# A change to a kernel

A Trainium2 kernel in raw Bass. Each change is traced through the code before it is run; then its result is given, and at the end why.

## The inputs

From the reference program:

~~~python
D_MODEL = 1024
BATCH = 1
SEQ = 256
DEPTH = 2
CHUNK = 64
HG_HEADS = 4
HG_DK = 128
HG_W = HG_HEADS * HG_DK
RET_HEADS = 4
RET_DK = 128
RET_DV = 256
RET_QK = RET_HEADS * RET_DK
RET_V = RET_HEADS * RET_DV
ML_HEADS = 4
ML_DK = 128
ML_DV = 256
ML_QK = ML_HEADS * ML_DK
ML_V = ML_HEADS * ML_DV
CONV_W = 4
D_FF = 4 * D_MODEL
EPS = 1e-6
GATE_CAP = 15.0
ROPE_BASE = 10000.0
N_EVEN = (DEPTH + 1) // 2
N_ODD = DEPTH // 2
EVEN_IN = 4 * HG_W + 2 * RET_QK + 2 * RET_V
EVEN_OUT = HG_W + RET_V
ODD_IN = 2 * ML_QK + 2 * ML_V + 2 * ML_HEADS
DEPTH_2 = 1
DN_HEADS = 4
DN_HEAD_DIM = 128
DN_WIDTH = DN_HEADS * DN_HEAD_DIM
DN_CONV = 4
DN_CHUNK = 64
MB_HEADS = 8
MB_HEAD_DIM = 64
MB_WIDTH = MB_HEADS * MB_HEAD_DIM
MB_BLOCK = 256
MB_TOPK = 3
MB_QCHUNK = 32
N_BRANCH = 2
IN_COLS = 4 * DN_WIDTH + 2 * DN_HEADS + 4 * MB_WIDTH + N_BRANCH * D_MODEL
NORM_EPS = 1e-6
_drawn_inputs = setup_inputs
def setup_inputs(seed=0):
    out = dict(first_inputs(seed))
    for name, value in second_inputs(seed + 1).items():
        if name != "x":
            out[name + "_2"] = value
    return out
def setup_inputs(seed=0):
    import zlib
    import numpy as np
    out = dict(_drawn_inputs(seed))
    spreads = {}
    factors = {'hg_lower_bound': 2.918,
     'od_conv_b': 7.428,
     'g_pre_2': 8.0,
     'g_post_2': 8.0,
     'a_log_2': 5.963,
     'dn_norm_g_2': 8.0}
    for name, (base, spread) in spreads.items():
        noise = np.random.default_rng([zlib.crc32(name.encode()), seed]).standard_normal(out[name].shape)
        drawn = base * np.exp(spread * noise) if base else spread * noise
        out[name] = jnp.asarray(drawn.astype(out[name].dtype))
    for name, factor in factors.items():
        out[name] = (out[name] * factor).astype(out[name].dtype)
    return out
~~~

## The kernel

This version passes the check below. Parts that the changes do not touch are left out, as marked.

~~~python
from contextlib import ExitStack
import numpy as np
import concourse.bass as bass
import concourse.mybir as mybir
from concourse.alu_op_type import AluOpType as ALU
F32 = mybir.dt.float32
F32R = mybir.dt.float32r
BF16 = mybir.dt.bfloat16
ACT = mybir.ActivationFunctionType
AX = mybir.AxisListType.X
P = 128
T = 256
TT = T // P
D = 1024
DC = D // P
EPS = 1e-6
H = 4
# ... lines 18 to 23 left out
def plan_tiles():
# ... lines 25 to 27 left out
            tiles.append((name, "A", w, c0 + 256 * i, 0))
# ... lines 29 to 57 left out
    feature_major("dq", "w_in", 0)
    token_major("dz", "w_in", 1536)
    feature_major("dv", "w_in", 1024)
# ... lines 61 to 74 left out
LAST = {}
# ... lines 76 to 78 left out
    LAST[_t[0]] = _n + 1
# ... lines 80 to 92 left out
def plan_lin():
# ... lines 94 to 105 left out
    g += ["*n2a", "*n2b", "dk", "*dgate", "dq", "*drowg", "*dkn", "dz", "dv", "*dqn", "*dbeta", "*drow", "*dkt", "bq",
# ... lines 107 to 139 left out
    at, out = 0, {}
# ... lines 141 to 147 left out
COLS = [("n0g", 8), ("n0m", 8), ("n1g", 8), ("n1m", 8), ("gpre", 8), ("hlb", 12), ("hgn", 1), ("retn", 2), ("mln", 2),
        ("dnn", 1), ("convw", 32), ("convb", 8), ("convd", 48), ("bshift", 8), ("bscale", 8), ("c", 8),
# ... lines 150 to 157 left out
O_AT = dict(q=0, k=1024, v=2048, og=4096, w=6144, pt=7680, rows=9216, gt=13312, junk=13568, pre=15616, y=0)
S_AT = dict(k=0, q=1024, v=2048, bq=3072, qg=4096, vb=5120, D=6144, at=7168, X=8192, Y=9216, Pm=10240, am=11264,
            qk=13312, z=14336, rows=15360,
            pre=10240,
            sqk=9216, sqq=8192, dia=6144, beta=8192,
# ... lines 163 to 168 left out
def build(nc, weights, cols, rows, const, const_even, masks, x_in, out, stop=None):
    with ExitStack() as ctx:
        def sb(name, shape, dt=F32):
            return ctx.enter_context(nc.sbuf_tensor(name, shape, dt))
        def sem(name):
            return ctx.enter_context(nc.semaphore(name))
# ... lines 175 to 191 left out
        arena = sb("arena", [P, ARENA])
        lin = [ctx.enter_context(nc.psum_tensor(f"lin{i}", [P, 1024], F32)) for i in range(2)]
        acc = ctx.enter_context(nc.psum_tensor("acc", [P, 2048], F32))
        def col(name, i=0, n=1, rows_=P):
            return colbuf[0:rows_, COL[name] + i:COL[name] + i + n]
# ... lines 197 to 216 left out
        act_step = sem("act_step")
        dve_step = sem("dve_step")
        ss_ready = sem("ss_ready")
        ms_ready = sem("ms_ready")
        sd_ready = sem("sd_ready")
        xn_ready = sem("xn_ready")
        ht_hi = sem("ht_hi")
        f_hi_ready = sem("f_hi_ready")
        f_ready = sem("f_ready")
        x_done = sem("x_done")
        c_ready = sem("c_ready")
        wg_hi_ready = sem("wg_hi_ready")
        wg_ready = sem("wg_ready")
        tanh_ready = sem("tanh_ready")
        abs_ready = sem("abs_ready")
# ... lines 232 to 237 stand in the diff
        l2_sq = sem("l2_sq")
        l2_done = sem("l2_done")
        erow_ready = sem("erow_ready")
        kbg_ready = sem("kbg_ready")
        qg_ready = sem("qg_ready")
        at_ready = sem("at_ready")
        am_ready = sem("am_ready")
        p_done = sem("p_done")
        p_copied = sem("p_copied")
        lv_done = sem("lv_done")
        diag_ready = sem("diag_ready")
        cols_done = sem("cols_done")
        cols_read = sem("cols_read")
        half_done = sem("half_done")
        inv_ready = sem("inv_ready")
# ... lines 253 to 279 left out
            def after(s, n=1):
                seen[s.name] = seen.get(s.name, 0) + n
                eng.wait_ge(s, seen[s.name])
            return after
        def filled(eng, name):
            if name in SPECIAL:
                eng.wait_ge(lin_special, SPECIAL[name] + 1)
            else:
                eng.wait_ge(tile_used, ORDINAL[LAST[name]])
        def pair(name):
            return lin[LIN[name] % 2]
        def freed(name):
            return lin_free[LIN[name] % 2]
        def read_out(eng, name):
            eng.wait_ge(freed(name), LIN[name] // 2 + 1)
# ... lines 295 to 307 left out
        def _(sp):
            for t in range(TT):
                sp.dma_start(x[:, t, :], x_in[0, t * P:(t + 1) * P, :]).then_inc(x_loaded[t], 16)
            for n in range(n_tiles):
                if n >= RAW:
                    sp.wait_ge(tile_split, n - RAW + 1)
                sp.dma_start(raw[:, n % RAW, :], weights[n]).then_inc(loaded[n % RAW], 16)
            updates = {"even": 1, "mlp0": 2, "odd": 3, "mlp1": 4, "second": 5, None: 5}[stop]
            for t in range(TT):
                sp.wait_ge(x_done, TT * (updates - 1) + t + 1)
                sp.dma_start(out[0, t * P:(t + 1) * P, :], x[:, t, :]).then_inc(s_out, 16)
            sp.wait_ge(s_out, 16 * TT)
        @block.gpsimd
        def _(pool):
            pool.wait_ge(x_loaded[1], 16)
            pool.dma_start(msk[:, :], masks).then_inc(s_even, 16)
# ... lines 324 to 329 stand in the diff
                            pool.wait_ge(at_ready, 1)
                        if l >= 4:
                            pool.wait_ge(p_done, l - 2)
                        m = msk[:, l * P:(l + 1) * P].bitcast(BF16).rearrange("p (o t) -> p o t", o=1).to_broadcast([P, 8, P])
                        a = S_AT["am"] + (l % 2) * 1024
                        pool.tensor_tensor(arena[:, a:a + 1024].rearrange("p (n t) -> p n t", n=8),
                                           arena[:, S_AT["at"]:S_AT["at"] + 1024].rearrange("p (n t) -> p n t", n=8), m,
                                           ALU.mult).then_inc(am_ready, 1)
                    read_out(pool, "gate")
                elif i > 0:
                    pool.wait_ge(x_done, TT * i)
                pool.dma_start(rowbuf[:, :], rows[i:i + 1, :].to_broadcast([P, D])).then_inc(s_row, 16)
        @block.tensor
        def _(pe):
            after = counter(pe)
            late = []
# ... lines 346 to 353 left out
            def passes(dst, st_hi, st_lo, mv_hi, mv_lo, first, last):
                pe.matmul(dst, st_hi, mv_hi, start=first, stop=False)
                pe.matmul(dst, st_hi, mv_lo, start=False, stop=False)
                return pe.matmul(dst, st_lo, mv_hi, start=False, stop=last)
# ... lines 358 to 403 left out
            def transposes(names, src, first=0):
                for i, name in enumerate(names):
                    open_pair(name)
                    for c in range(4):
                        for t in range(TT):
                            at = c * T + t * P
                            mm = pe.transpose(pair(name)[:, at:at + P], src(first + 4 * i + c, t), ident)
# ... lines 411 to 425 left out
            def chunk(k):
                while late and k >= late[0][0]:
                    read_out(pe, late.pop(0)[1])
                return h_hi[:, k, :], h_lo[:, k, :]
            def head_outputs(dst, width, pt, v):
                for h in range(H):
                    for t in range(TT):
                        at = (t * H + h) * width
                        for s in range(t + 1):
                            mm = pe.matmul(dst[:, at:at + width], pt(h, s, t), v(h, s), start=(s == 0), stop=(s == t))
# ... lines 436 to 454 left out
            def level_scores(l):
# ... lines 456 to 462 left out
                if l == 0:
                    read_out(pe, "hq")
# ... lines 465 to 494 left out
            read_out(pe, "hi")
# ... lines 496 to 512 left out
            read_out(pe, "rv0")
            read_out(pe, "rv1")
# ... lines 515 to 538 left out
            def gate_rows(name, source, gt):
                open_pair(name)
                read_out(pe, source)
# ... lines 542 to 571 left out
            after(silu_ready, 2)
# ... lines 573 to 580 left out
            read_out(pe, "mv0")
            read_out(pe, "mv1")
# ... lines 583 to 607 left out
            def at(name, n=P, off=0):
                return arena[:, S_AT[name] + off:S_AT[name] + off + n]
            def srow(i):
                return row(i, S_AT["rows"])
            def fill(name, half):
                (project_feature_major if name in ("dk", "dq", "dv", "bq", "bk") else project_token_major)(name, (half,))
            def sum_squares(src):
                after(l2_sq)
                for i in range(8):
                    mm = pe.matmul(acc[:, i:i + 1], at(src, P, i * P), ones[:, 0:1], start=True, stop=True)
# ... lines 618 to 627 left out
            fill("dq", 0)
            gate_rows("drowg", "dgate", S_AT["gt"])
            sum_squares("sqk")
            fill("dq", 1)
            inverse_lengths("dkn")
            project_token_major("dz")
            fill("dv", 0)
            after(cols_read)
            sum_squares("sqq")
            fill("dv", 1)
# ... lines 638 to 640 left out
            to_columns((7, 8, 4, 3, 0), S_AT["rows"])
            to_all_partitions("dbeta", 0, base=S_AT["rows"])
            to_all_partitions("drow", 7, base=S_AT["rows"])
# ... lines 644 to 650 left out
            def head_transposes(name, src):
                open_pair(name)
                for t in range(TT):
                    for h in range(H):
                        i = t * H + h
                        mm = pe.transpose(pair(name)[:, i * P:(i + 1) * P], at(src, P, h * T + t * P), ident)
# ... lines 657 to 659 left out
            to_all_partitions("deg", 3, P, P, base=S_AT["rows"])
            fill("bq", 1)
            after(silu_ready, 3)
# ... lines 663 to 697 left out
            read_out(pe, "dvt")
# ... lines 699 to 724 left out
            read_out(pe, "bq")
            read_out(pe, "bk")
            for g in range(2):
                if g == 1:
                    after(bs_ready)
                for i in range(4):
                    h = 4 * g + i
                    p0 = 64 * (h % 2)
                    q, k = (arena[p0:p0 + 64, S_AT[n] + (h // 2) * T:S_AT[n] + (h // 2 + 1) * T] for n in ("bq", "bk"))
# ... lines 734 to 737 left out
            read_out(pe, "dyt")
# ... lines 739 to 747 left out
            for g in range(3):
                read_out(pe, f"bt{g}")
            read_out(pe, "bv")
# ... lines 751 to 763 left out
            read_out(pe, "byt")
# ... lines 765 to 784 left out
        def _(act):
            after = counter(act)
            steps = [0]
            split_next = [0]
            def link(ins):
                steps[0] += 1
                ins.then_inc(act_step, 1)
                act.wait_ge(act_step, steps[0])
            def split_until(n):
                for j in range(split_next[0], min(n, n_tiles)):
                    if is_ada(j):
                        continue
                    o = ORDINAL[j]
                    act.wait_ge(loaded[j % RAW], 16 * (j // RAW + 1))
                    if o >= SPLIT:
                        act.wait_ge(tile_used, o - SPLIT + 1)
                    act.copy(w_hi[:, o % SPLIT, :], raw[:, j % RAW, :]).then_inc(hi_done, 1)
                split_next[0] = max(split_next[0], min(n, n_tiles))
            def ahead(name):
                split_until(past(name, 2))
# ... lines 805 to 811 left out
            def squares_in(t):
                act.activation(arena[:, 4096 + t * D:4096 + (t + 1) * D], x[:, t, :], ACT.Square,
                               accum_out=stat[:, t:t + 1]).then_inc(ss_ready, 1)
                tile_root(t)
            def residual(name, then_norm=True):
                split_until(LAST[name] + 1)
                for t in range(TT):
                    accumulated(act, name, t)
                    act.activation(arena[:, 4096 + t * D:4096 + (t + 1) * D], acc[:, t * D:(t + 1) * D], ACT.Square,
# ... lines 821 to 825 left out
            def to_h(names, gain, bias=None, dst=h_hi, first=0):
                for i, name in enumerate(names):
                    filled(act, name)
                    for c in range(4):
                        k = first + 4 * i + c
                        ins = act.activation(dst[:, k, :], pair(name)[:, c * T:(c + 1) * T], ACT.Identity,
                                             scale=gain(k), bias=0.0 if bias is None else bias(k))
                        if c % 2 == 1:
                            ins.then_inc(ht_hi, 1)
            def head_squares(width, junk):
                for i in range(TT * H):
                    ins = act.activation(arena[:, junk + i * width:junk + (i + 1) * width], acc[:, i * width:(i + 1) * width], ACT.Square,
# ... lines 838 to 841 left out
            def mlp(l):
                for i in range(8):
                    ahead(f"up{l}_{i}")
                    name = f"up{l}_{i}"
                    filled(act, name)
# ... lines 847 to 849 left out
                    act.activation(r, pair(name)[:, :], ACT.Relu).then_inc(freed(name), 1)
                    read_out(act, name)
                    if i >= 2:
                        act.wait_ge(tile_used, ORDINAL[LAST[f"down{l}_{i - 2}"]])
                    act.activation(f_hi[:, i % 2, :, :], r.rearrange("p (c t) -> p c t", c=4), ACT.Square).then_inc(f_hi_ready, 1)
                    if i < 7:
                        split_until(past(f"up{l}_{i}", 3))
# ... lines 857 to 862 left out
            split_until(1)
            act.wait_ge(s_small, 32)
            to_h(["n0a", "n0b"], lambda k: col("n0g", k))
            after(diff_ready)
            act.activation(stat[:, 72:84], stat[:, 60:72], ACT.Exp).then_inc(decay_ready, 1)
            ahead("hf")
            filled(act, "hf")
            act.activation(ev("Z0"), pair("hf")[:, :], ACT.Sigmoid).then_inc(freed("hf"), 1)
            ahead("hq")
            filled(act, "hq")
            act.activation(ev("qs"), pair("hq")[:, :], ACT.Silu).then_inc(freed("hq"), 1)
            after(f_gate_ready)
            act.activation(ev("D"), ev("Z0"), ACT.Ln).then_inc(logf_ready, 1)
            ahead("hi")
            filled(act, "hi")
            act.copy(ev("vhg"), pair("hi")[:, :]).then_inc(freed("hi"), 1)
# ... lines 879 to 881 left out
            def swap_halves(name):
                ahead(name)
                filled(act, name)
# ... lines 885 to 888 left out
            def copy_out(name, dst, func=ACT.Copy):
                ahead(name)
                filled(act, name)
                act.activation(dst.rearrange("p (t c) -> p t c", t=TT) if len(dst.shape) == 2 else dst,
                               pair(name)[:, :].rearrange("p (t c) -> p t c", t=TT), func).then_inc(freed(name), 1)
# ... lines 894 to 900 left out
            copy_out("rv0", half_of("rv", 0))
            level_exp()
            copy_out("rv1", half_of("rv", 1))
            level_exp()
            act.wait_ge(rope_ready, 2)
            copy_out("hg", ev("ghg"), ACT.Silu)
            level_exp()
            copy_out("rg0", half_of("gret", 0), ACT.Silu)
# ... lines 909 to 912 left out
            split_until(LAST["rg1"] + 1)
            def y_gain(k):
                return col("hgn") if k < 4 else col("retn", k % 2)
            to_h(["y0a"], y_gain)
            after(o_done)
            head_squares(256, E_AT["junk"])
            copy_out("rg1", half_of("gret", 1), ACT.Silu)
            to_h(["y0b"], y_gain, first=4)
            split_until(LAST["rg1"] + 3)
            to_h(["y0c"], y_gain, first=8)
            residual("ev_out", stages("mlp0"))
            if not stages("mlp0"):
                return
            act.activation(stat[:, 48:56], col("c", 0, 8), ACT.Silu).then_inc(c_ready, 1)
            to_h(["n0c", "n0d"], lambda k: col("n0m", k))
            mlp(0)
            residual("down0_7", stages("odd"))
            if not stages("odd"):
                return
            def gate_weights(name):
# ... lines 933 to 940 stand in the diff
                ins.then_inc(silu_ready, 1)
            def odd_half(name, j):
                return arena[:, O_AT[name]:O_AT[name] + 2048].rearrange("p (t c) -> p t c", t=TT)[:, :, j * 512:(j + 1) * 512]
            gate_weights("wg1")
            to_h(["n1a", "n1b"], lambda k: col("n1g", k))
            ahead("mq")
            copy_out("mq", arena[:, O_AT["pre"]:O_AT["pre"] + 1024])
            conv_silu(O_AT["q"], ("convb", 0))
            copy_out("mk", arena[:, O_AT["pre"] + 1024:O_AT["pre"] + 2048])
            filled(act, "mrowg")
            after(tanh_ready)
            act.activation(row(0), pair("mrowg")[0:H, 0:T], ACT.Tanh, scale=1 / 15.0, bias=stat[0:H, 60:61])
            act.activation(row(1), pair("mrowg")[0:H, T:2 * T], ACT.Tanh, scale=1 / 15.0,
                           bias=stat[0:H, 61:62]).then_inc(freed("mrowg"), 1)
            after(abs_ready)
            act.activation(row(3), row(2), ACT.Exp, scale=-1.0).then_inc(exp_ready, 1)
            split_until(LAST["mk"] + 3)
            copy_out("mv0", odd_half("v", 0))
            conv_silu(O_AT["k"], ("convb", 4))
            split_until(LAST["mv0"] + 3)
            act.wait_ge(cols_read, 1)
            act.activation(stat[:, 72:80], stat[:, 64:72], ACT.Exp).then_inc(exp_ready, 1)
            copy_out("mv1", odd_half("v", 1))
            after(w_diff_ready)
            w = arena[:, O_AT["w"]:O_AT["w"] + 1536]
            act.activation(w, w, ACT.Exp, scale=-1.0).then_inc(w_exp_ready, 1)
            split_until(LAST["mv1"] + 3)
            copy_out("mo0", odd_half("og", 0), ACT.Sigmoid)
            after(o_done)
            head_squares(256, O_AT["junk"])
            split_until(LAST["mo1"] + 1)
            to_h(["y1a"], lambda k: col("mln", k % 2))
            copy_out("mo1", odd_half("og", 1), ACT.Sigmoid)
            split_until(LAST["mo1"] + 3)
            to_h(["y1b"], lambda k: col("mln", k % 2), first=4)
# ... lines 976 to 978 left out
            to_h(["n1c", "n1d"], lambda k: col("n1m", k))
# ... lines 980 to 983 left out
            def at(name, n=1024, off=0):
                return arena[:, S_AT[name] + off:S_AT[name] + off + n]
            def srow(i):
                return row(i, S_AT["rows"])
            def root_lengths():
                after(ms_ready)
                act.activation(stat[:, 32:40], stat[:, 16:24], ACT.Sqrt).then_inc(sd_ready, 1)
            gate_weights("wg2")
            to_h(["n2a", "n2b"], lambda k: ada_col[:, 8 + k:9 + k], lambda k: ada_col[:, k:k + 1])
            copy_out("dk", at("pre"))
            conv_silu(S_AT["k"])
            act.wait_ge(silu_ready, 3)
            act.activation(at("sqk"), at("k"), ACT.Square).then_inc(l2_sq, 1)
            split_until(LAST["dk"] + 3)
            filled(act, "drowg")
            act.activation(srow(0), pair("drowg")[0:H, 0:T], ACT.Sigmoid)
# ... lines 1000 to 1017 stand in the diff
            filled(act, "dbeta")
            act.copy(at("beta"), pair("dbeta")[:, :]).then_inc(freed("dbeta"), 1)
# ... lines 1020 to 1026 stand in the diff
            for i in range(8):
                ins = act.activation(at("vb", P, i * P), pair("dvt")[:, i * P:(i + 1) * P], ACT.Copy, scale=stat[:, 128 + i:129 + i])
            ins.then_inc(freed("dvt"), 1)
            split_until(LAST["bq"] + 3)
            after(p_done)
            act.copy(at("X"), acc[:, 0:1024]).then_inc(inv_ready, 1)
            evac = {2: "bk", 4: "bv", 6: "bz"}
            for l in range(2, 8):
                split_until(LAST["bq"] + 2 + l)
                after(p_done)
                act.copy(at("Pm"), acc[:, 0:1024]).then_inc(p_copied, 1)
                if l in evac:
                    copy_out(evac[l], at(evac[l]), ACT.Silu if l == 6 else ACT.Copy)
            copy_out("gd0", at("sig_gd0"), ACT.Sigmoid)
            after(u_done)
            act.activation(at("wt", 512), acc[:, 512:1024], ACT.Copy, scale=-1.0).then_inc(wt_ready, 1)
# ... lines 1043 to 1045 left out
            head_squares(128, S_AT["vb"])
            split_until(LAST["gd0"] + 3)
            copy_out("gd1", at("sig_gd1"), ACT.Sigmoid)
            to_h(["dyt"], lambda k: col("dnn"), dst=f_hi[:, 1, :, :])
            after(mx_ready)
            for h in range(8):
                for t in range(TT):
                    s = at("s", P * (t + 1), h * 384 + t * P)
                    i = t * 8 + h
                    ins = act.activation(s, s, ACT.Exp, bias=stat[:, 16 + i:17 + i], accum_out=stat[:, 32 + i:33 + i])
            ins.then_inc(be_ready, 1)
            ahead("dn_out")
            for g in range(3):
                filled(act, f"bt{g}")
                act.copy(at("pt", 1024, g * 1024), pair(f"bt{g}")[:, :]).then_inc(freed(f"bt{g}"), 1)
            split_until(LAST["dn_out"] + 3)
            copy_out("gm0", at("sig_gm0"), ACT.Sigmoid)
            to_h(["byt"], lambda k: 1.0, dst=f_hi[:, 0, :, :])
            copy_out("gm1", at("sig_gm1"), ACT.Sigmoid)
            to_h(["y2a", "y2b"], lambda k: 1.0)
            ahead("mb_out")
            residual("out", False)
        @block.vector
        def _(dve):
            after = counter(dve)
            steps = [0]
            split_next = [0]
            def link(ins):
                steps[0] += 1
                ins.then_inc(dve_step, 1)
                dve.wait_ge(dve_step, steps[0])
            def split_until(n):
                for j in range(split_next[0], min(n, n_tiles)):
                    r = raw[:, j % RAW, :]
                    if is_ada(j):
                        i, part = int(TILES[j][0][3:]), TILES[j][4] // 512
                        dve.wait_ge(loaded[j % RAW], 16 * (j // RAW + 1))
                        if i >= 2 and part == 0:
                            dve.wait_ge(lin_special, SPECIAL[f"ada{i - 2}"] + 1)
                        a = ada_acc[:, i % 2, :]
                        for k in range(4):
                            w = r[:, k * 512:(k + 1) * 512]
                            ck = stat[:, 48 + 4 * part + k:49 + 4 * part + k]
                            if part == 0 and k == 0:
                                link(dve.tensor_scalar(a, w, ck, None, ALU.mult))
                            elif k < 3:
                                link(dve.scalar_tensor_tensor(a, w, ck, a, ALU.mult, ALU.add))
                            else:
                                dve.scalar_tensor_tensor(a, w, ck, a, ALU.mult, ALU.add).then_inc(tile_split, 1)
                                dve.wait_ge(tile_split, j + 1)
                        continue
                    o = ORDINAL[j]
                    dve.wait_ge(hi_done, o + 1)
                    dve.tensor_tensor(w_lo[:, o % SPLIT, :], r, w_hi[:, o % SPLIT, :].bitcast(F32),
                                      ALU.subtract).then_inc(tile_split, 1)
                split_next[0] = max(split_next[0], min(n, n_tiles))
            def ahead(name):
                split_until(past(name, 2))
            def root(n, width):
                after(ss_ready)
                dve.tensor_scalar(stat[:, 16:16 + n], stat[:, 0:n], 1.0 / width, EPS, ALU.mult, ALU.add).then_inc(ms_ready, 1)
                after(sd_ready)
                link(dve.reciprocal(stat[:, 0:n], stat[:, 32:32 + n]))
            def tile_root(t, meanwhile=lambda: None):
                after(ss_ready)
                dve.tensor_scalar(stat[:, 16 + t:17 + t], stat[:, t:t + 1], 1.0 / D, EPS, ALU.mult, ALU.add).then_inc(ms_ready, 1)
# ... lines 1112 to 1117 left out
            def to_h(names, gain, bias=None, dst=(h_hi, h_lo), first=0):
                for i, name in enumerate(names):
                    for c in range(4):
# ... lines 1121 to 1123 left out
                        src = pair(name)[:, c * T:(c + 1) * T]
                        hi = dst[0][:, k, :].bitcast(F32)
                        lo = dst[1][:, k, :]
                        if bias is None:
                            ins = dve.scalar_tensor_tensor(lo, src, gain(k), hi, ALU.mult, ALU.subtract)
                        else:
                            tmp = arena[:, 4096 + k * T:4096 + (k + 1) * T]
                            link(dve.tensor_scalar(tmp, src, gain(k), bias(k), ALU.mult, ALU.add))
                            ins = dve.tensor_tensor(lo, tmp, hi, ALU.subtract)
                    ins.then_inc(freed(name), 1)
            def residual(name, then_norm=True, row=None):
                split_until(LAST[name] + 1)
# ... lines 1136 to 1138 left out
                for t in range(TT):
# ... lines 1140 to 1142 left out
                    dve.scalar_tensor_tensor(x[:, t, :], gained, stat[:, t:t + 1], x[:, t, :], ALU.mult, ALU.add).then_inc(x_done, 1)
# ... lines 1144 to 1148 left out
            split_until(1)
            to_h(["n0a", "n0b"], lambda k: col("n0g", k))
            hl = col("hlb", 0, 12).rearrange("p (r h) -> p r h", r=3)
# ... lines 1152 to 1157 left out
            link(dve.tensor_tensor(stat[:, 84:88], stat[:, 72:76], stat[:, 76:80], ALU.add))
            link(dve.tensor_tensor(stat[:, 84:88], stat[:, 84:88], stat[:, 80:84], ALU.add))
            link(dve.reciprocal(stat[:, 84:88], stat[:, 84:88]))
            link(dve.tensor_tensor(stat[:, 84:88], stat[:, 72:76], stat[:, 84:88], ALU.mult))
            link(dve.tensor_scalar(stat[:, 60:64], stat[:, 84:88], -1.0, 1.0, ALU.mult, ALU.add))
            ahead("hf")
            dve.wait_ge(freed("hf"), LIN["hf"] // 2 + 1)
            for h in range(H):
                ins = dve.tensor_scalar(ev("Z0", T, h * T), ev("Z0", T, h * T), stat[:, 60 + h:61 + h], stat[:, 84 + h:85 + h],
                                        ALU.mult, ALU.add)
            ins.then_inc(f_gate_ready, 1)
            dve.wait_ge(f_gate_ready, 1)
            dve.tensor_scalar(ev("k"), ev("Z0"), -1.0, 1.0, ALU.mult, ALU.add).then_inc(z_ready, 1)
            link(dve.memset(ev("scd"), 0.0))
            dve.wait_ge(s_const, 16)
            ahead("hq")
            after(logf_ready)
            for h in range(H):
                ins = dve.tensor_tensor_scan(ev("b", T, h * T), const_of("reset"), ev("D", T, h * T), 0.0, ALU.mult, ALU.add)
            link(ins)
            def diffs(l):
# ... lines 1179 to 1195 left out
                else:
                    link(dve.tensor_tensor(d[:, :, 0, :], end(0), b[:, :, 0, :], ALU.subtract))
                    dve.tensor_tensor(d[:, :, 0, :], d[:, :, 0, :], end(1), ALU.add)
                    dve.tensor_tensor(d[:, :, 1, :], end(1), b[:, :, 1, :], ALU.subtract)
                    dve.tensor_copy(d[:, :, 2, :], b[:, :, 2, :])
                    ins = dve.tensor_tensor(d[:, :, 3, :], b[:, :, 3, :], end(2), ALU.add)
# ... lines 1202 to 1211 left out
            def keep(l):
# ... lines 1213 to 1217 left out
                dst = ev("scd").rearrange("p (n t) -> p n t", n=8)
                src = acc[:, a:a + 1024].rearrange("p (n t) -> p n t", n=8)
                msk_l = msk[:, l * P:(l + 1) * P].rearrange("p (o t) -> p o t", o=1).to_broadcast([P, 8, P])
                dve.copy_predicated(dst, msk_l, src).then_inc(level_free, 1)
# ... lines 1222 to 1224 left out
            read_out(dve, "hq")
            def rope(name, dst):
                ahead(name)
                after(swap_ready)
                for j in range(2):
                    s = slice(j * 512, (j + 1) * 512)
                    dve.tensor_tensor(ev(dst)[:, s], pair(name)[:, s], ev_const("cos"), ALU.mult)
                    ins = dve.tensor_tensor(ev("ghg")[:, s], ev("ghg")[:, s], ev_const("sin"), ALU.mult)
                    if j == 1:
                        ins.then_inc(freed(name), 1)
                dve.wait_ge(freed(name), LIN[name] // 2 + 1)
                dve.tensor_tensor(ev(dst), ev(dst), ev("ghg"), ALU.add).then_inc(rope_ready, 1)
            ahead("hi")
# ... lines 1238 to 1245 left out
            for l, name in ((3, "rv0"), (4, "rv1"), (5, "hg"), (6, "rg0")):
# ... lines 1247 to 1249 left out
                ahead(name)
# ... lines 1251 to 1256 left out
            def scaled_heads(width, dst, heads, gate=None):
                for t in range(TT):
                    for h in heads:
                        i = t * H + h
                        src = acc[:, i * width:(i + 1) * width]
                        if gate is None:
                            ins = dve.tensor_scalar(dst(t, h), src, stat[:, i:i + 1], None, ALU.mult)
                        else:
                            ins = dve.scalar_tensor_tensor(dst(t, h), src, stat[:, i:i + 1], gate(t, h), ALU.mult, ALU.mult)
# ... lines 1266 to 1269 left out
            read_out(dve, "hg")
            scaled_heads(128, lambda t, h: ev("y", P, t * 1536 + h * P), range(H),
                         lambda t, h: ev("ghg", P, t * 512 + h * P)).then_inc(o_used, 1)
            split_until(LAST["rg1"] + 1)
# ... lines 1274 to 1279 left out
            def y_gain(k):
                return col("hgn") if k < 4 else col("retn", k % 2)
# ... lines 1282 to 1286 left out
            read_out(dve, "rg0")
            scaled_heads(256, y_ret, (0, 1), lambda t, h: ev("gret", 256, t * 1024 + h * 256)).then_inc(o_used, 1)
            ahead("rg1")
            read_out(dve, "rg1")
# ... lines 1291 to 1294 left out
            split_until(LAST["rg1"] + 3)
# ... lines 1296 to 1299 left out
            def mlp(l):
                for i in range(8):
                    ahead(f"up{l}_{i}")
                    if i > 1 and ada_summed(l, i - 2):
                        ada_columns(int(ada_summed(l, i - 2)[3:]))
                    read_out(dve, f"up{l}_{i}")
# ... lines 1306 to 1311 left out
            def ada_columns(i):
                filled(dve, f"ada{i}")
                p = pair(f"ada{i}")[:, 0:4]
                if i < 2:
                    dve.tensor_tensor(ada_col[:, 4 * i:4 * i + 4], p, col("bshift", 4 * i, 4), ALU.add).then_inc(freed(f"ada{i}"), 1)
                else:
                    j = 4 * (i - 2)
                    dst = ada_col[:, 8 + j:12 + j]
                    dve.tensor_tensor(dst, p, col("bscale", j, 4), ALU.add).then_inc(freed(f"ada{i}"), 1)
                    read_out(dve, f"ada{i}")
                    link(dve.tensor_scalar(dst, dst, 1.0, None, ALU.add))
                    dve.tensor_tensor(dst, dst, col("gpre", j, 4), ALU.mult)
            to_h(["n0c", "n0d"], lambda k: col("n0m", k))
# ... lines 1325 to 1329 left out
            def gate_weights(name):
                after(wg_hi_ready)
                dve.tensor_tensor(wg_lo[:, :], col(name, 0, 64), wg_hi[:, :].bitcast(F32), ALU.subtract).then_inc(wg_ready, 1)
            def row(i, base=O_AT["rows"]):
                return arena[0:H, base + i * T:base + (i + 1) * T]
            def conv(name, pre, dst, weight, chunk, taps=4):
                read_out(dve, name)
                for j in reversed(range(taps)):
                    o = taps - 1 - j
                    for b in range(4):
                        src = arena[:, pre + b * T:pre + (b + 1) * T - o]
                        d = arena[:, dst + b * T + o:dst + (b + 1) * T]
                        w = col(weight, (chunk + b) * taps + j)
                        if o == 0:
                            ins = dve.tensor_scalar(d, src, w, None, ALU.mult)
                        else:
                            ins = dve.scalar_tensor_tensor(d, src, w, d, ALU.mult, ALU.add)
                    if j > 0:
                        link(ins)
                ins.then_inc(conv_ready, 1)
            def log1p_exp(src, mag, e, z, z2, dst):
                dve.scalar_tensor_tensor(mag, src, -1.0, src, ALU.mult, ALU.max).then_inc(abs_ready, 1)
                after(exp_ready)
                link(dve.tensor_scalar(z2, e, 2.0, None, ALU.add))
# ... lines 1354 to 1356 left out
                link(dve.tensor_scalar(dst, z2, 1.0 / 17, None, ALU.mult))
                for i in range(7, 0, -1):
                    link(dve.scalar_tensor_tensor(dst, dst, 1.0 / (2 * i + 1), z2, ALU.add, ALU.mult))
                link(dve.scalar_tensor_tensor(dst, dst, 1.0, z, ALU.add, ALU.mult))
                link(dve.tensor_scalar(z2, src, 0.0, None, ALU.max))
                link(dve.scalar_tensor_tensor(dst, dst, 2.0, z2, ALU.mult, ALU.add))
            gate_weights("wg1")
            dve.tensor_scalar(stat[0:H, 60:62], col("gateb", 0, 2, H), 1 / 15.0, None, ALU.mult).then_inc(tanh_ready, 1)
            to_h(["n1a", "n1b"], lambda k: col("n1g", k))
            ahead("mq")
            filled(dve, "mgate")
            dve.tensor_copy(arena[:, O_AT["gt"]:O_AT["gt"] + 16], pair("mgate")[:, 0:16]).then_inc(freed("mgate"), 1)
            conv("mq", O_AT["pre"], O_AT["q"], "convw", 0)
            ahead("mk")
            read_out(dve, "mrowg")
            link(dve.tensor_scalar(row(1), row(1), -15.0, None, ALU.mult))
            log1p_exp(row(1), row(2), row(3), row(4), row(5), row(6))
            split_until(LAST["mk"] + 3)
            link(dve.tensor_scalar(row(6), row(6), -1.0, None, ALU.mult))
            link(dve.memset(row(10), 1.0))
            link(dve.tensor_tensor_scan(row(11), row(10), row(6), 0.0, ALU.mult, ALU.add))
            link(dve.scalar_tensor_tensor(row(7), row(0), 15.0, row(11), ALU.mult, ALU.subtract))
            link(dve.tensor_tensor_scan(row(8), row(10), row(7), 0.0, ALU.mult, ALU.max))
            link(dve.tensor_tensor(row(9), row(11), row(8), ALU.add))
            dve.tensor_scalar(row(9), row(9), -1.0, None, ALU.mult).then_inc(rows_ready, 1)
            ahead("mv0")
            conv("mk", O_AT["pre"] + 1024, O_AT["k"], "convw", 4)
            split_until(LAST["mv0"] + 3)
# ... lines 1385 to 1387 left out
            ahead("mv1")
            filled(dve, "mrow")
            w3 = arena[:, O_AT["w"]:O_AT["w"] + 1536].rearrange("p (h t) -> p h t", h=H)
            for h in range(H):
                src = pair("mrow")[:, h * T:(h + 1) * T]
                dve.tensor_scalar(w3[:, h, 0:T], src, stat[:, 56 + h:57 + h], 0.0, ALU.subtract, ALU.max)
                ins = dve.tensor_scalar(w3[:, h, T:T + P], src[:, P:T], stat[:, 60 + h:61 + h], 0.0, ALU.subtract, ALU.max)
            ins.then_inc(freed("mrow"), 1)
            read_out(dve, "mrow")
            dve.engine_nop().then_inc(w_diff_ready, 1)
            split_until(LAST["mv1"] + 3)
# ... lines 1399 to 1404 left out
            ahead("mo0")
            filled(dve, "mden")
            after(exp_ready)
            dve.tensor_copy(stat[:, 80:88], pair("mden")[:, 0:8]).then_inc(freed("mden"), 1)
            read_out(dve, "mden")
# ... lines 1410 to 1415 left out
            dve.tensor_scalar(stat[:, 16:24], stat[:, 16:24], 1.0 / 256, EPS, ALU.mult, ALU.add).then_inc(ms_ready, 1)
# ... lines 1417 to 1422 left out
            read_out(dve, "mo0")
            scaled_heads(256, y_odd, (0, 1),
                         lambda t, h: arena[:, O_AT["og"] + t * D + h * 256:O_AT["og"] + t * D + (h + 1) * 256]).then_inc(o_used, 1)
            split_until(LAST["mo1"] + 1)
            to_h(["y1a"], lambda k: col("mln", k % 2))
            ahead("mo1")
            read_out(dve, "mo1")
            y_last = half(arena[:, 0:2 * D], 1)
            dve.tensor_tensor(y_last, y_last, half(arena[:, O_AT["og"]:O_AT["og"] + 2 * D], 1), ALU.mult).then_inc(o_used, 1)
            split_until(LAST["mo1"] + 3)
            to_h(["y1b"], lambda k: col("mln", k % 2), first=4)
# ... lines 1434 to 1436 left out
            to_h(["n1c", "n1d"], lambda k: col("n1m", k))
# ... lines 1438 to 1441 left out
            def at(name, n=1024, off=0):
                return arena[:, S_AT[name] + off:S_AT[name] + off + n]
            def srow(i):
                return row(i, S_AT["rows"])
            gate_weights("wg2")
            to_h(["n2a", "n2b"], lambda k: ada_col[:, 8 + k:9 + k], lambda k: ada_col[:, k:k + 1])
            ahead("dk")
            filled(dve, "dgate")
            dve.tensor_copy(at("gt", 16), pair("dgate")[:, 0:16]).then_inc(freed("dgate"), 1)
            conv("dk", S_AT["pre"], S_AT["k"], "convd", 4)
            split_until(LAST["dk"] + 3)
            def over_blocks(m):
                return m.rearrange("p (o t) -> p o t", o=1).to_broadcast([P, 8, P])
            def lengths(reads):
                after(cols_done)
                dve.tensor_scalar(stat[:, 16:24], acc[:, 0:8], EPS, None, ALU.add).then_inc(cols_read, 1)
                dve.wait_ge(cols_read, reads)
                dve.engine_nop().then_inc(ms_ready, 1)
                after(sd_ready)
                link(dve.reciprocal(stat[:, 0:8], stat[:, 32:40]))
                r8 = stat[:, 0:8].rearrange("p (n o) -> p n o", o=1).to_broadcast([P, 8, P])
                dve.tensor_tensor(at("dia").rearrange("p (n t) -> p n t", n=8), over_blocks(ident), r8, ALU.mult).then_inc(diag_ready, 1)
            def normalised(name, dst, scale):
                filled(dve, name)
                dve.scalar_tensor_tensor(at(dst), at(dst), scale, pair(name)[:, :], ALU.mult, ALU.mult).then_inc(freed(name), 1)
# ... lines 1467 to 1475 stand in the diff
            def end(a):
                return g[:, :, a, 63:64].to_broadcast([H, TT, 64])
            dve.tensor_tensor(less[:, :, 0, :], g[:, :, 0, :], end(0), ALU.subtract)
            dve.tensor_copy(less[:, :, 1, :], g[:, :, 1, :])
            dve.tensor_copy(whole[:, :, 0, :], g[:, :, 0, :])
            link(dve.tensor_tensor(whole[:, :, 1, :], g[:, :, 1, :], end(0), ALU.add))
# ... lines 1482 to 1491 stand in the diff
            after(cols_done)
            dve.tensor_copy(stat[:, 96:136], acc[:, 0:40]).then_inc(cols_read, 1)
            dve.wait_ge(cols_read, 4)
            link(dve.tensor_tensor(stat[:, 136:140], stat[:, 124:128], stat[:, 132:136], ALU.mult))
            normalised("dqn", "q", 128 ** -0.5)
            filled(dve, "drow")
            for h in range(H):
                for t in range(TT):
                    for a in range(2):
                        c = h * T + t * P + a * 64
                        j = 96 + (a * TT + t) * H + h
                        ins = dve.tensor_scalar(at("D", 64, c), pair("drow")[:, c:c + 64], stat[:, j:j + 1], 0.0, ALU.subtract, ALU.min)
            ins.then_inc(freed("drow"), 1)
            read_out(dve, "drow")
            dve.engine_nop().then_inc(w_diff_ready, 1)
            filled(dve, "dkt")
            for h in range(H):
                i = H + h
                dve.tensor_scalar(at("kbg", P, h * P), pair("dkt")[:, i * P:(i + 1) * P], stat[:, 136 + h:137 + h], None, ALU.mult)
                ins = dve.tensor_scalar(at("ke", P, h * P), pair("dkt")[:, h * P:(h + 1) * P], stat[:, 112 + h:113 + h], None, ALU.mult)
# ... lines 1512 to 1518 stand in the diff
            dve.tensor_tensor(at("qg", 512).rearrange("p (h t) -> p h t", h=H), q3,
                              pair("deg")[:, 0:512].rearrange("p (h t) -> p h t", h=H), ALU.mult).then_inc(freed("deg"), 1)
            read_out(dve, "deg")
            dve.engine_nop().then_inc(qg_ready, 1)
            after(w_exp_ready)
            d8 = at("D").rearrange("p (n t) -> p n t", n=8)
            link(dve.tensor_tensor(d8, d8, over_blocks(const_of("causal")[:, 0:P]), ALU.mult))
            read_out(dve, "dbeta")
            link(dve.tensor_tensor(at("at"), at("D"), at("beta"), ALU.mult))
            after(sc_done)
            dve.tensor_tensor(at("qk"), at("D"), acc[:, 1024:2048], ALU.mult)
            dve.tensor_tensor(at("at"), at("at"), acc[:, 0:1024], ALU.mult).then_inc(at_ready, 1)
            dve.wait_ge(at_ready, 1)
            y8, a8 = (at(n).rearrange("p (n t) -> p n t", n=8) for n in ("Y", "at"))
            link(dve.tensor_tensor(y8, a8, over_blocks(msk[:, P:2 * P].bitcast(BF16)), ALU.mult))
            dve.tensor_tensor(y8, over_blocks(ident), y8, ALU.subtract).then_inc(inv_ready, 1)
            ahead("bq")
            split_until(LAST["bq"] + 3)
            for l in range(2, 8):
                split_until(LAST["bq"] + 2 + l)
# ... lines 1539 to 1546 left out
            ahead("gd0")
            after(u_done)
            dve.tensor_copy(at("v1", 512), acc[:, 1536:2048]).then_inc(v_ready, 1)
            filled(dve, "gate")
            after(s_row, 16)
            dve.tensor_tensor(at("grow"), pair("gate")[:, :], rowbuf[:, :], ALU.add).then_inc(freed("gate"), 1)
# ... lines 1553 to 1555 left out
            split_until(LAST["gd0"] + 3)
            ahead("gd1")
            to_h(["dyt"], lambda k: col("dnn"), dst=(f_hi[:, 1, :, :], f_lo[:, 1, :, :]))
            blk = const_of("block").rearrange("p (o t) -> p o t", o=1).to_broadcast([P, 4, 384])
            for g in range(2):
                after(bs_done)
                dve.scalar_tensor_tensor(at("s", 1536, g * 1536).rearrange("p (h t) -> p h t", h=4), sc[:, :, 0:384], 64 ** -0.5,
                                         blk, ALU.mult, ALU.add).then_inc(bs_ready, 1)
# ... lines 1564 to 1568 left out
            def gated(i, gate):
                read_out(dve, gate)
# ... lines 1571 to 1574 left out
                else:
                    own = acc[:, i * 1024:(i + 1) * 1024].rearrange("p (t c) -> p t c", t=TT)
                    link(dve.tensor_tensor(sig, own, sig, ALU.mult))
                    dve.tensor_tensor(mix, mix, sig, ALU.add).then_inc(mix_ready, 1)
            ahead("dn_out")
# ... lines 1580 to 1582 left out
            split_until(LAST["dn_out"] + 3)
            filled(dve, "by")
# ... lines 1585 to 1587 left out
            dve.tensor_tensor(y16, pair("by")[:, :].rearrange("p (n d) -> p n d", d=64), inv, ALU.mult).then_inc(freed("by"), 1)
            read_out(dve, "by")
            read_out(dve, "bz")
            dve.tensor_tensor(at("ymb"), at("ymb"), at("bz"), ALU.mult).then_inc(o_used, 1)
            ahead("gm0")
            to_h(["byt"], lambda k: 1.0, dst=(f_hi[:, 0, :, :], f_lo[:, 0, :, :]))
            ahead("gm1")
# ... lines 1595 to 1601 left out
            ahead("mb_out")
            residual("out", False, at("grow"))
def _host_layout(i):
# ... lines 1605 to 1638 left out
    put("convd", np.stack([chunks(r) for r in np.asarray(i["conv_w_2"][0])], 2).reshape(P, -1))
# ... lines 1640 to 1662 left out
~~~

## The check

Each version is built for the chip and then run in the instruction-level simulator with its race detector on. The run must end, and the outputs must be finite and agree with the reference within bounds. A version can fail by a data race, a semaphore race, a deadlock, NaN or inf, wrong values, a read of memory that it has not written, or a refusal by the build. The simulator fills memory that was never written with NaN and refuses most reads of bytes that still belong to an earlier tile.

## Change 1, to the kernel above

~~~diff
--- before.py
+++ after.py
@@ -232,6 +232,8 @@
         exp_ready = sem("exp_ready")
         rows_ready = sem("rows_ready")
         conv_ready = sem("conv_ready")
+        v_conv = sem("v_conv")
+        pool_step = sem("pool_step")
         silu_ready = sem("silu_ready")
         w_diff_ready = sem("w_diff_ready")
         w_exp_ready = sem("w_exp_ready")
@@ -324,6 +326,23 @@
             pool.dma_start(arena[:, E_AT["even"]:E_AT["even"] + CE_W], const_even).then_inc(s_even, 16)
             for i in range({"even": 1, "mlp0": 2, "odd": 3, "mlp1": 4}.get(stop, 6)):
                 if i == 5:
+                    read_out(pool, "dv")
+                    steps = 0
+                    for j in reversed(range(4)):
+                        o = 3 - j
+                        for b in range(4):
+                            src = arena[:, S_AT["pre"] + 2048 + b * T:S_AT["pre"] + 2048 + (b + 1) * T - o]
+                            d = arena[:, S_AT["v"] + b * T + o:S_AT["v"] + (b + 1) * T]
+                            w = col("convd", (8 + b) * 4 + j)
+                            if o == 0:
+                                ins = pool.tensor_scalar(d, src, w, None, ALU.mult)
+                            else:
+                                ins = pool.scalar_tensor_tensor(d, src, w, d, ALU.mult, ALU.add)
+                        if j > 0:
+                            steps += 1
+                            ins.then_inc(pool_step, 1)
+                            pool.wait_ge(pool_step, steps)
+                    ins.then_inc(v_conv, 1)
                     pool.wait_ge(s_even, 32)
                     for l in range(2, 8):
                         if l == 2:
@@ -933,8 +952,8 @@
                 act.copy(wg_hi[:, :], col(name, 0, 64)).then_inc(wg_hi_ready, 1)
             def row(i, base=O_AT["rows"]):
                 return arena[0:H, base + i * T:base + (i + 1) * T]
-            def conv_silu(dst, bias=None):
-                after(conv_ready)
+            def conv_silu(dst, bias=None, done=conv_ready):
+                after(done)
                 for b in range(4):
                     d = arena[:, dst + b * T:dst + (b + 1) * T]
                     ins = act.activation(d, d, ACT.Silu, bias=0.0 if bias is None else col(bias[0], bias[1] + b))
@@ -1000,18 +1019,18 @@
             act.activation(srow(1), pair("drowg")[0:H, T:2 * T], ACT.Identity, bias=col("dtb", 0, 1, H)).then_inc(freed("drowg"), 1)
             root_lengths()
             copy_out("dq", at("pre", 1024, 1024))
+            split_until(LAST["dq"] + 3)
+            conv_silu(S_AT["q"])
+            act.wait_ge(silu_ready, 4)
+            act.activation(at("sqq"), at("q"), ACT.Square).then_inc(l2_sq, 1)
             after(abs_ready)
             act.activation(stat[0:H, 60:61], col("alog", 0, 1, H), ACT.Exp)
             act.activation(srow(3), srow(2), ACT.Exp, scale=-1.0).then_inc(exp_ready, 1)
-            split_until(LAST["dq"] + 3)
+            copy_out("dz", at("z"), ACT.Silu)
             act.wait_ge(rows_ready, 2)
             act.wait_ge(exp_ready, 3)
             act.activation(srow(3), srow(9), ACT.Exp)
             act.activation(srow(4), srow(2), ACT.Exp).then_inc(erow_ready, 1)
-            copy_out("dz", at("z"), ACT.Silu)
-            conv_silu(S_AT["q"])
-            act.wait_ge(silu_ready, 4)
-            act.activation(at("sqq"), at("q"), ACT.Square).then_inc(l2_sq, 1)
             split_until(LAST["dz"] + 3)
             root_lengths()
             copy_out("dv", at("pre", 1024, 2048))
@@ -1020,7 +1039,7 @@
             after(w_diff_ready)
             act.activation(at("D"), at("D"), ACT.Exp).then_inc(w_exp_ready, 1)
             split_until(LAST["dv"] + 3)
-            conv_silu(S_AT["v"])
+            conv_silu(S_AT["v"], done=v_conv)
             copy_out("bq", at("bq"))
             act.wait_ge(cols_read, 4)
             filled(act, "dvt")
@@ -1467,9 +1486,13 @@
                 read_out(dve, name)
                 dve.engine_nop().then_inc(l2_done, 1)
             lengths(2)
+            ahead("dq")
+            conv("dq", S_AT["pre"] + 1024, S_AT["q"], "convd", 0)
+            normalised("dkn", "k", 1.0)
+            split_until(LAST["dq"] + 3)
             read_out(dve, "drowg")
             log1p_exp(srow(1), srow(2), srow(3), srow(4), srow(5), srow(6))
-            ahead("dq")
+            ahead("dz")
             link(dve.tensor_scalar(srow(1), srow(6), stat[0:H, 60:61], -1.0, ALU.mult, ALU.mult))
             link(dve.tensor_tensor_scan(srow(7), const_of("reset", H), srow(1), 0.0, ALU.mult, ALU.add))
             g, less, whole, rest = (srow(i).rearrange("p (t a m) -> p t a m", t=TT, a=2) for i in (7, 8, 9, 2))
@@ -1482,10 +1505,6 @@
             for a in range(2):
                 ins = dve.tensor_tensor(rest[:, :, a, :], end(1), less[:, :, a, :], ALU.subtract)
             ins.then_inc(rows_ready, 1)
-            normalised("dkn", "k", 1.0)
-            split_until(LAST["dq"] + 3)
-            conv("dq", S_AT["pre"] + 1024, S_AT["q"], "convd", 0)
-            ahead("dz")
             split_until(LAST["dz"] + 3)
             lengths(3)
             ahead("dv")
@@ -1512,7 +1531,6 @@
             ins.then_inc(freed("dkt"), 1)
             read_out(dve, "dkt")
             dve.engine_nop().then_inc(kbg_ready, 1)
-            conv("dv", S_AT["pre"] + 2048, S_AT["v"], "convd", 8)
             split_until(LAST["dv"] + 3)
             filled(dve, "deg")
             q3 = at("q").rearrange("p (h t) -> p h t", h=H)[:, :, P:T]
~~~

### Trace

1. The diff in order:
 - Two new semaphores, `v_conv` and `pool_step`.
 - Pool, `i == 5`: the four-tap convolution of dv. It reads arena 12288..13311 (`pre` 10240 + 2048) and `col("convd", ...)`, and writes arena 2048..3071 (`v`). It increments `pool_step` three times and `v_conv` once.
 - `conv_silu` gains `done=conv_ready`.
 - ACT: q's silu and square (`q` 1024, `sqq` 8192) move before the `abs_ready` exps; `copy_out("dz")` moves before the `rows_ready` wait.
 - ACT: v's silu now waits on `v_conv`.
 - DVE: `conv("dq")`, `normalised("dkn")` and `split_until(LAST["dq"] + 3)` move before `log1p_exp`; `ahead("dz")` follows `log1p_exp`.
 - DVE: the same three lines and `ahead("dz")` leave their old place; `conv("dv")` goes.

2. Pool loop by hand. j=3, o=0: four `tensor_scalar` over 256 columns. b=0 reads 12288..12543 and writes 2048..2303 with convd column (8+0)*4+3 = 35. Then `pool_step` reaches 1 and is waited for at 1. j=2, o=1: b=0 reads 12288..12542, writes 2049..2303, column 34; step 2. j=1, o=2: step 3. j=0, o=3: b=3 reads 13056..13308, writes 2819..3071, column 44; `v_conv` reaches 1. The largest column is 11*4+3 = 47, inside `("convd", 48)`. The removed DVE `conv` has the same slices, weights and tap order, so the values agree in fp32.

3. Does Pool read a tap's accumulator before it is complete? Each tap touches one block once, and the next tap follows `pool.wait_ge(pool_step, steps)`. The increment sits on b=3 only. The Trainium skill's GPSIMD page warns that cores are not held together between Pool instructions, but core k serves the same 16 partitions of each and takes its share of N+1 after its share of N. The b=3 completion needs all eight cores, so b=0..2 are complete in every core. No operand crosses partitions. The same argument covers `v_conv` for the final tap. Closed.

4. Who writes the inputs? `copy_out("dv", at("pre", 1024, 2048))` writes 12288..13311 and increments `freed("dv")`; Pool's `read_out(pool, "dv")` waits for exactly that use. PE opens the next use of that pair only after it is freed, so a foreign increment cannot fill the count first. The convd columns live in `colbuf`; ACT passed `act.wait_ge(s_small, 32)` long before that copy, which orders them for Pool by way of ACT. The lines that issue the column load are left out.

5. Operand legality. All operands are fp32 SBUF on partitions 0..127; none is PSUM, which Pool could not touch. `w` is a [P, 1] slice, the other scalar is absent. Pool already runs `tensor_tensor`. `tensor_scalar` and `scalar_tensor_tensor` on Pool are new, and the Trainium skill does not say whether the latter is accepted there. This cannot be closed from print and remains a risk, not a finding.

6. Is `v` written too early? The old conv followed `kbg` and `ke`; now Pool may write 2048..3071 while DVE writes those. Their offsets are in left-out lines. Had either overlapped 2048..3071, the old conv, which ran after them and before their PE use, would have overwritten them. Printed neighbours are k 0..1023, q 1024..2047 and bq from 3072. The odd stage's v and y there were consumed before the n2 normalisation. The overlap is excluded.

7. Is the dv pre region overwritten while Pool reads it? `am` is 11264 + (l%2)*1024, so l=3 writes 12288..13311. That writer is Pool itself, after the taps, with no Pool wait on `v_conv` in between; on the chip each core reads its own partitions in the earlier instruction first. The l=2 write at 11264..12287 overlies dq's pre; its conv on DVE precedes `at_ready`. DVE's `qk` starts at 13312, just past the region. No conflict with other engines; Pool's own overwrite at l=3 has no wait on the last taps and stays open.

8. Can Pool's new waits starve anything? `read_out(pool, "dv")` needs ACT's dv copy, which depends on no Pool output of i=5. Afterwards Pool reaches `s_even` 32 and `at_ready`. `at_ready` comes from DVE, which no longer waits on conv dv. ACT waits for `v_conv` once, and only then gives PE `silu_ready` 5. No path returns to Pool before `v_conv`.

9. Semaphore counts. silu: q and k of the odd stage 1 and 2, then second-stage k 3, q 4, v 5. ACT's `wait_ge(silu_ready, 4)` still follows q, and PE's `after(silu_ready, 2)` plus 3 gives 5. `conv_ready` now gets 4 increments (mq, mk, dk, dq) and ACT waits 4 times. `exp_ready` still reaches 3 before `wait_ge(exp_ready, 3)`; `rows_ready` reaches 2 as before; `l2_sq` is sqk then sqq.

10. Deadlock on the reordered stretch. Count tiles relative to dk, two per name, taking `past(name, 2)` as two beyond (its lines are left out): dk 2, dq 4, dz 6, dv 8.
 - DVE `lengths(2)` needs `cols_done` for sqk; PE needs only tile 3 and `l2_sq`. ACT `root_lengths` answers `ms_ready`.
 - ACT `copy_out("dq")` splits hi to 6, then waits for tile 4, whose lo part DVE made in `ahead("dk")`. DVE `ahead("dq")` takes lo to 6, then conv dq waits for that copy.
 - ACT splits to 7 before waiting for `conv_ready`. DVE conv dq increments it without needing tile 7.
 - DVE `normalised("dkn")` needs PE's dkn: `diag_ready` was given in `lengths(2)`, and dq's pair is freed. DVE then splits to 7, and hi 7 is already issued.

11. Further: DVE `log1p_exp` gives `abs_ready`. ACT, past sqq, answers `exp_ready`. DVE `ahead("dz")` asks for hi 8; ACT issues it in `copy_out("dz")` before waiting for tile 6, whose lo exists since `ahead("dq")`. Does ACT's dz copy wait on rows? No: PE's dz follows dkn, and its pair held drowg, freed earlier. DVE then gives `rows_ready`; ACT gives `erow_ready` and splits to 9, where DVE also goes. PE has dv half 0 from lo 7, and sqq is ready. The chain goes forward. SPLIT's value is left out, but ACT's hi 7 is asked after tile 4 was used, as before.

12. Data in the moved blocks. DVE writes q at 1024..2047 after reading pre 11264..12287, filled by ACT's dq copy. ACT's square writes 8192..9215, whose next tenant `beta` comes later on ACT; PE reads sqq after `l2_sq`, before dbeta. z takes 14336..15359, and rows begin at 15360, so the early dz copy is disjoint from live rows. `normalised("dkn")` rewrites k after sqk was read. `lengths(3)` rewrites `dia` after `filled(dve, "dkn")`, so PE has read the old one. The alog exponent in stat 60 is still made before `exp_ready` and used after it.

13. Weighing. No miscount or cycle is found in the printed lines, and no race but Pool's own overwrite at l=3, which stays open. The riskiest new access is Pool's write of `v` followed by ACT's silu in place, closed by `conv_silu(S_AT["v"], done=v_conv)`. What remains is that overwrite, whether `scalar_tensor_tensor` builds on Pool, and the left-out offsets and tile helpers. The forecast is a pass, with a build refusal as the main alternative.

Verdict before the run: it passes the check (chance of passing: 81 in 100).

### Result

The version was refused by the build.

~~~text
ValueError: I-376: Engine Pool is invalid for TensorScalarPtr instruction. Must be DVE. A scalar_tensor_tensor runs only on the Vector engine (DVE), and the compiler refuses the program. Use nc.vector.scalar_tensor_tensor
  line 1678, in kernel: build(nc, out=out, **aps)
  line 322, in build: @block.gpsimd
  line 340, in _: ins = pool.scalar_tensor_tensor(d, src, w, d, ALU.mult, ALU.add)
~~~

## Trying a fix

Step 5 named this risk and left it open. The message says that Pool cannot run `scalar_tensor_tensor`, which is for DVE only. Line 340 is the `else` branch of the Pool convolution that change 1 added, reached at j=2, o=1, b=0; the four `tensor_scalar` calls at j=3 got past the builder. No other Pool line uses the refused call. This repair keeps the taps on Pool and forms each as a product, a completion wait and an add, so it needs scratch. Columns 11264..12287, dq's `pre`, serve: ACT waits for dq's `conv_ready` before it frees dv, and the next printed writer is Pool's own `am` at l=2. Columns from 13312 would not do, since DVE writes `qk` there without waiting for this convolution.

~~~diff
--- before.py
+++ after.py
@@ -338,5 +338,9 @@
                                 ins = pool.tensor_scalar(d, src, w, None, ALU.mult)
                             else:
-                                ins = pool.scalar_tensor_tensor(d, src, w, d, ALU.mult, ALU.add)
+                                tmp = arena[:, S_AT["am"] + b * T:S_AT["am"] + (b + 1) * T - o]
+                                steps += 1
+                                pool.tensor_scalar(tmp, src, w, None, ALU.mult).then_inc(pool_step, 1)
+                                pool.wait_ge(pool_step, steps)
+                                ins = pool.tensor_tensor(d, tmp, d, ALU.add)
                         if j > 0:
                             steps += 1
@@ -344,4 +348,5 @@
                             pool.wait_ge(pool_step, steps)
                     ins.then_inc(v_conv, 1)
+                    pool.wait_ge(v_conv, 1)
                     pool.wait_ge(s_even, 32)
                     for l in range(2, 8):
~~~

Pool now issues only `tensor_scalar`, which passed the builder at j=3, and `tensor_tensor`, which it already ran. `pool_step` ends at 15: three tap steps and twelve products, each waited for. The wait on `v_conv` completes the last scratch read before `am` overwrites it and closes no cycle. What remains is a later check on Pool's `tensor_scalar` with a column operand, a left-out tenant of 11264..12287, or a fault in the reordering that the refusal hid. Chance of passing: 83 in 100.

The patched version passed the check.

The pass confirms that Pool builds `tensor_scalar` and `tensor_tensor` here, and that the scratch raised no race; it was not run on a chip. The patch cures the fault and keeps the taps on Pool. It gives up the multiply and add in one instruction, and no run tested the `v_conv` wait alone.

## Why change 1 failed

The deciding rule is an engine rule and comes from the message: a `scalar_tensor_tensor` runs only on the Vector engine. Before the change these taps were made by `conv("dv", S_AT["pre"] + 2048, S_AT["v"], "convd", 8)` on DVE, which accepts the call. Moving them to Pool removed that protection. Offsets, semaphores and data play no part in the refusal.

On a chip. The build refuses this version, so no program exists and nothing reaches a chip.

The trace in hindsight. Step 5 went wrong. It quoted no line and wrote that the operation on Pool "cannot be closed from print and remains a risk, not a finding"; step 13 then ranked it below a pass. It checked dtype, memory and partitions, and left open whether the engine takes the instruction. The printed code gave a warning: every other `scalar_tensor_tensor` shown is called on `dve`, while Pool's one printed compute call before the change is `tensor_tensor`. That pattern is no proof, but the builder's engine rule decides the case at the printed call. A chance of 81 was too high for a new engine and instruction pair left open.

Step 6 has a smaller error: it places the odd stage's "v and y" at 2048..3071. Only v starts at 2048; y is `arena[:, 0:2 * D]`, which is 0..2047. Its claim that the old conv ran before PE's use of `kbg` and `ke` is not shown either: `kbg_ready` was given before `conv("dv", ...)`, and PE's use stands in left-out lines, as do the two offsets. Step 8 says that DVE "no longer waits on conv dv" before `at_ready`. DVE no longer runs it, and PE gives `sc_done` before its `after(silu_ready, 3)`, so this holds. No cycle closes, because Pool waits for `at_ready` only after it has given `v_conv`.

The refused version never ran, so its result tests none of the order claims. The patched version keeps the reordering of steps 9 to 12 and passed, which bears them out for the simulator. It adds waits and scratch on Pool, so steps 3, 7 and 8 are supported only in that changed form. No second fault showed.

To carry over. When a change moves a computation to another engine, check each instruction against what that engine accepts before tracing order or offsets. A `scalar_tensor_tensor` on Pool is refused by the build, while `tensor_scalar` with `ALU.mult` and `tensor_tensor` with `ALU.add` or `ALU.mult` build there in the kernels shown.
